# A change to a kernel

A Trainium2 kernel in Tile. Each change is traced through the code before it is run; then its result is given, and at the end why.

## The inputs

From the reference program:

~~~python
D_MODEL = 1024
BATCH = 1
SEQ = 128
DEPTH = 1
DEC_BATCH = 1
DEC_SEQ = 1024
PAST_LEN = 128
GRID_W = 64
GLA_HEADS = 4
GLA_DK = D_MODEL // 16
GLA_DV = D_MODEL // 8
GLA_LOWRANK = 16
GLA_GATE_NORM = 16.0
HGRN_HEADS = 4
HGRN_EXPAND = D_MODEL // 8
HGRN_DV = D_MODEL // 8
GLA_KW = GLA_HEADS * GLA_DK
GLA_VW = GLA_HEADS * GLA_DV
HGRN_KW = HGRN_HEADS * HGRN_EXPAND
HGRN_VW = HGRN_HEADS * HGRN_DV
IN_SIZES = (GLA_KW, GLA_KW, GLA_VW, GLA_VW, 2 * GLA_LOWRANK, HGRN_KW, 2 * HGRN_KW, HGRN_VW, HGRN_VW)
IN_WIDTH = GLA_KW * 2 + GLA_VW * 2 + 2 * GLA_LOWRANK + HGRN_KW * 3 + HGRN_VW * 2
FFN_HIDDEN = ((8 * D_MODEL // 3 + 127) // 128) * 128
CONV_W = 3
CHUNK = 16
EPS = 1e-6
kernel_name = 'hybrid_gla_hgrn2_diffusion_step'
_drawn_inputs = setup_inputs
def setup_inputs(seed: int = 0) -> dict:
    key = jax.random.key(seed)
    ks = jax.random.split(key, 24)
    n = lambda i, shape: jax.random.normal(ks[i], shape, jnp.float32)
    return {
        'x_prompt': n(0, (BATCH, SEQ, D_MODEL)),
        'x_sample': n(1, (DEC_BATCH, DEC_SEQ, D_MODEL)),
        'state_gla': 0.5 * n(2, (DEC_BATCH, DEPTH, 2, GLA_HEADS, GLA_DK, GLA_DV)),
        'state_hgrn': 0.5 * n(3, (DEC_BATCH, DEPTH, 2, HGRN_HEADS, HGRN_EXPAND, HGRN_DV)),
        'c': n(4, (DEC_BATCH, D_MODEL)),
        'c_ctx': n(5, (D_MODEL,)),
        'w_ada': 0.5 * D_MODEL ** -0.5 * n(6, (DEPTH, D_MODEL, 6 * D_MODEL)),
        'b_ada': 0.02 * n(7, (DEPTH, 6 * D_MODEL)),
        'norm1': 1.0 + 0.02 * n(8, (DEPTH, D_MODEL)),
        'norm2': 1.0 + 0.02 * n(9, (DEPTH, D_MODEL)),
        'w_in': D_MODEL ** -0.5 * n(10, (DEPTH, D_MODEL, IN_WIDTH)),
        'w_gla_up': GLA_LOWRANK ** -0.5 * n(11, (DEPTH, 2, GLA_LOWRANK, GLA_KW)),
        'b_gla': 0.1 * n(12, (DEPTH, 2, GLA_KW)),
        'hgrn_lb': 0.5 * n(13, (DEPTH + 1, 2, HGRN_KW)),
        'gla_norm': 1.0 + 0.02 * n(14, (DEPTH, GLA_DV)),
        'hgrn_norm': 1.0 + 0.02 * n(15, (DEPTH, HGRN_DV)),
        'w_out': D_MODEL ** -0.5 * n(16, (DEPTH, D_MODEL, D_MODEL)),
        'w_ffn_up': D_MODEL ** -0.5 * n(17, (DEPTH, D_MODEL, 2 * FFN_HIDDEN)),
        'ffn_conv': (CONV_W * CONV_W) ** -0.5 * n(18, (DEPTH, CONV_W, CONV_W, 2 * FFN_HIDDEN)),
        'b_ffn_conv': 0.02 * n(19, (DEPTH, 2 * FFN_HIDDEN)),
        'w_ffn_down': FFN_HIDDEN ** -0.5 * n(20, (DEPTH, FFN_HIDDEN, D_MODEL)),
        'final_norm': 1.0 + 0.02 * n(21, (D_MODEL,)),
    }
def setup_inputs(seed=0):
    import zlib
    import numpy as np
    out = dict(_drawn_inputs(seed))
    spreads = {}
    factors = {'state_gla': 8.0,
     'state_hgrn': 7.513,
     'norm2': 8.0,
     'gla_norm': 8.0,
     'hgrn_norm': 8.0,
     'b_ffn_conv': 8.0,
     'final_norm': 2.749}
    for name, (base, spread) in spreads.items():
        noise = np.random.default_rng([zlib.crc32(name.encode()), seed]).standard_normal(out[name].shape)
        drawn = base * np.exp(spread * noise) if base else spread * noise
        out[name] = __import__('jax').numpy.asarray(drawn.astype(out[name].dtype))
    for name, factor in factors.items():
        out[name] = (out[name] * factor).astype(out[name].dtype)
    return out
~~~

## The kernel

This version passes the check below. Parts that the changes do not touch are left out, as marked.

~~~python
from contextlib import ExitStack, nullcontext
from itertools import chain
import concourse.bass as bass
import concourse.tile as tile
from concourse import mybir
from concourse._compat import with_exitstack
F32 = mybir.dt.float32
F32R = mybir.dt.float32r
BF16 = mybir.dt.bfloat16
U8 = mybir.dt.uint8
AF = mybir.ActivationFunctionType
ALU = mybir.AluOpType
# ... lines 13 to 15 left out
D = 1024
NS = 1024
NT = 1152
NTILE = 9
KT = 8
BL = 384
# ... lines 22 to 40 left out
def kernel_body(ctx: ExitStack, tc: tile.TileContext, ins, outs, stop=None):
    nc = tc.nc
    y_prompt, y_sample, new_gla, new_hgrn = outs
    def pool(stack, name, bufs, space=None, side=None):
        kw = {} if space is None else {"space": space}
        if side is not None:
# ... lines 47 to 79 left out
    slots = {"w": [wpa], "raw": [rawp], "n": 0, "fixed": None, "raws": [], "hold": False, "held": []}
    def turn(key):
        slots["n"] += 1
        return slots[key][slots["n"] // 2 % len(slots[key])]
    def next_raw():
        slots["raws"].append(slots["raws"].pop(0))
        return slots["raws"][-1]
    def load_w(srcs, shape, eng, high=nc.scalar):
        if slots["fixed"]:
            raw = next_raw()
            hi, lo = slots["fixed"].pop(0)
            slots["fixed"].append((hi, lo))
        else:
            wp = turn("w")
            raw = turn("raw").tile([P] + shape, F32, name="raw", tag="raw")
# ... lines 95 to 105 left out
        if slots["hold"]:
            slots["held"].append(split)
# ... lines 108 to 113 left out
    def reload_w_out(f):
        slots["n"] += 1
# ... lines 116 to 141 left out
    def seq_cols(c):
        seq.append((1, lambda: w_cols(w_in, c, nc.gpsimd)))
    def seq_wide(c):
        seq.append((2, lambda: w_wide(w_in, [c], nc.gpsimd)))
    stored = set()
    def seq_w_out(*fs):
        for f in fs:
            stored.add(len(seq))
            seq.append((1, lambda f=f: split_w_out(f)))
# ... lines 151 to 172 left out
    def held_cols():
        slots["hold"] = True
        w = w_cols(w_in, 3616 + 3 * P, nc.gpsimd)
        slots["hold"] = False
        return w
    seq.append((1, held_cols))
    n_in = len(seq)
    for f in (0, 1, 2, 7):
        seq.append((1, lambda f=f: reload_w_out(f)))
    seq.append((1, lambda: reload_w_out(0)))
# ... lines 183 to 214 left out
    def seq_product(p):
        for j in range(NPAIR):
            seq.append((1, lambda j=j: load_pair(p, j)))
    for p in (1, 2, 6):
        seq_product(p)
    seq.append((0, lambda: split_prompt()))
    for f in range(NHID):
        seq.append((1, lambda f=f: w_rows(w_down, f, nc.vector)))
    for p in (7, 5, 4, 3):
        seq_product(p)
    pos = {"used": 0, "issued": 0, "got": [], "end": n_in + 3, "slots": 3}
    def prefetch_w(limit=99):
        slots = 0
        k = pos["used"]
        while k < pos["end"] and slots + seq[k][0] <= min(limit, pos["slots"]):
            slots += seq[k][0]
            if k >= pos["issued"]:
                pos["got"].append(seq[k][1]())
                pos["issued"] = k + 1
            k += 1
    def next_w():
        prefetch_w()
        while pos["used"] in stored:
            pos["used"] += 1
            prefetch_w()
        pos["used"] += 1
        return pos["got"][pos["used"] - 1]
    def next_ws(n):
        prefetch_w()
        pos["used"] += n
        return pos["got"][pos["used"] - n : pos["used"]]
# ... lines 246 to 305 left out
    col = {}
    for nm, ap, n in (
# ... lines 308 to 312 left out
        ("hgrn_norm", ins["hgrn_norm"], 1),
        ("conv_b", ins["b_ffn_conv"].rearrange("o (k p) -> (o k) p", p=P), 44),
    ):
        nc.scalar.dma_start(vrow[r : r + n, :], ap)
        col[nm] = r
# ... lines 318 to 323 left out
    def rstd_of(sq_pool, x, tag, junk=None):
        if junk is None:
# ... lines 326 to 345 left out
    for i in range(2):
        ps = (ps_a, ps_mm)[i].tile([2 * 32, 512], F32, name="ada", tag=("ada", "mm")[i])
        psA.append(ps)
# ... lines 349 to 370 left out
    prefetch_w(1)
    for t in (3, 4, 5, 0, 1, 2):
        load_x(t)
        if t == 5:
            prefetch_w(2)
# ... lines 376 to 380 left out
    def ada_first(i):
# ... lines 382 to 386 left out
        for v in range(2):
            nc.vector.scalar_tensor_tensor(
# ... lines 389 to 391 left out
                vcol[:, col["norm1"] + 4 * i : col["norm1"] + 4 * i + 4],
# ... lines 393 to 397 left out
    l0 = vcol[:, col["lb"] : col["lb"] + 8]
    l1 = vcol[:, col["lb"] + 8 : col["lb"] + 16]
# ... lines 400 to 409 left out
    def modulate(g, xns, s, b, hi, lo, psum, tpool, lo_eng, each=None, t_act=(), kts=range(KT)):
        for kt in kts:
# ... lines 412 to 416 left out
            parts = [(0, BL, 1)] if g < 2 else [(0, 2 * P, 1), (2 * P, BL, 0)]
            for c0, c1, v in parts:
# ... lines 419 to 427 left out
            for (c0, c1, hp_), (_, _, lp_) in zip(h_, l_):
                nc.scalar.activation(hp_, t[:, c0:c1], AF.Copy)
                split_lo(lo_eng[kt % len(lo_eng)], lp_, t[:, c0:c1], hp_)
            if each is not None:
# ... lines 432 to 450 left out
    for g in (2, 1, 0):
# ... lines 452 to 457 left out
        def lr_part(kt, t):
            parts_lr.append((kt, t))
# ... lines 460 to 462 left out
            while parts_lr:
                kt, t = parts_lr.pop()
                j = kt % 4
                with tc.issue_after(last.ins) if last is not None else nullcontext():
# ... lines 467 to 484 left out
                ((ps_o, "o"), (ps_lv, "lv")),
                tp,
                (nc.vector,) if g == 2 and i == 0 else (nc.gpsimd, nc.vector),
                lr_part,
                (1, 3, 5) if g == 2 else (2, 5),
                range(4 * i, 4 * i + 4),
            )
        lrs = tp.tile([P, BL], F32, name="lrs", tag="lrs", bufs=1)
        nc.scalar.activation(lrs, plr, AF.Copy)
        nc.scalar.dma_start(scr_lr[g], lrs)
        if g == 2:
            wq = next_w()
            first_q[2] = evac(proj_d(wq, 2), "qj", 0.125)
            wk = next_w()
        elif g == 1:
            first_k[2] = evac(proj_d(wk, 2), "kj")
            first_q[1] = evac(proj_d(wq, 1), "qj", 0.125)
        else:
            first_k[1] = evac(proj_d(wk, 1), "kj")
            first_q[0] = evac(proj_d(wq, 0), "qj", 0.125)
            first_k[0] = evac(proj_d(wk, 0), "kj")
    mraw = wap_.tile([P, 7, P], F32, name="mraw", tag="wa")
    nc.sync.dma_start(mraw, ins["masks"])
    nc.vector.tensor_copy(masks, mraw)
    for j in range(0, P, LB):
        nc.vector.tensor_copy(low_masks[j : j + LB], mraw[j : j + LB, 0:NLOW, j : j + LB])
    es0.close()
    s2 = const.tile([P, KT, 2], F32, name="s2")
    b2 = const.tile([P, KT, 2], F32, name="b2")
    gate1, conv_c, last_head, w_late, again = {}, [], [], {}, {}
    vp = pool(es1, "v", 4)
    fbp = pool(es1, "fb", 2)
    kp = pool(es1, "k", 2)
    ktp = pool(es1, "kt", 2)
    mp = pool(es1, "m15", 3)
    stp = pool(es1, "stt", 23)
    qp = pool(es1, "q", 5)
    sp = pool(es1, "s", 8)
    op_ = pool(es1, "on", 3)
    sm = pool(es1, "small", 4)
    BN = [slice(b * BL, (b + 1) * BL) for b in range(3)]
    ORDER = (2, 1, 0)
    T_ORDER = (6, 7, 8, 3, 4, 5, 0, 1, 2)
    def proj_d_steps(w, b, done):
        hi, lo = w
        ps = ps_mm.tile([P, BL], F32, name="mm", tag="mm")
        n = 0
        for kt in range(KT):
            for a, h in ((hi, h1h), (hi, h1l), (lo, h1h)):
                anchor["fill"] = mm(ps, a[:, kt, :], h[kt][b], start=(n == 0), stop=(n == 23))
                n += 1
            if kt == KT - 1:
                done(ps)
            yield 3 * BL
    def proj_t_steps(w, t, done):
        ps = ps_mm.tile([P, 2 * P], F32, name="mm", tag="mm")
        ts_ = slice(t % 3 * P, (t % 3 + 1) * P)
        n = 0
        for kt in range(KT):
            hi, lo = w[kt // 4]
            for h, a in ((h1h, hi), (h1h, lo), (h1l, hi)):
                anchor["fill"] = mm(
                    ps, h[kt][t // 3][:, ts_], a[:, kt % 4, :], start=(n == 0), stop=(n == 23)
                )
                n += 1
            if kt == KT - 1:
                done(ps)
            yield 3 * 2 * P
    def cols_steps(into, nm, scale=1.0):
        w = next_w()
        for b in ORDER:
            def done(ps, b=b):
                into[b] = evac(ps, nm, scale)
            yield from proj_d_steps(w, b, done)
    def v_steps(into):
        w = next_w()
        vs = [vp.tile([P, NTILE, P], F32, name="v", tag="v") for _ in range(2)]
        into.extend(vs)
        for t in T_ORDER:
            def done(ps, t=t):
# ... lines 565 to 573 stand in the diff
                    anchor["sigmoid"] = nc.scalar.activation(g, ps, AF.Sigmoid)
                nc.vector.scalar_tensor_tensor(
                    g, ps, vcol[:, norm_col : norm_col + 1], g, op0=ALU.mult, op1=ALU.mult
                )
                into[b] = g
            yield from proj_d_steps(w, b, done)
    D_COLS, V_COLS = 9 * KT * BL, 3 * NTILE * KT * 2 * P
    class Group:
        pass
    groups = []
    for n in range(6):
        u = Group()
        u.gla = n < 2
        u.hd = n - 2
        u.tau = n
        u.heads = [(0, 64), (64, P)] if u.gla else [(0, P)]
        u.q, u.k, u.f, u.bb = {}, {}, {}, {}
        u.v, u.g = [], [{} for _ in u.heads]
        u.tot, u.res, u.stf, u.stb = {}, {}, {}, {}
# ... lines 593 to 599 stand in the diff
    IN_ORDER = [(half, f) for half in range(2) for f in range(7)]
    placed = []
    BEHIND = {
        "burst": {12: 3, 14: 6, 16: 9, 18: 12, 20: 16, 22: 20},
        "product": {10: 4, 11: 6, 17: 11, 18: 14, 19: 18},
        "keys": {10: 5, 16: 10, 17: 13, 18: 17},
    }
    def behind(kind, n, at):
        if n < 5 or at not in BEHIND[kind]:
            return nullcontext()
        return tc.issue_after(placed[BEHIND[kind][at]].ins)
    def fill_steps():
        early = []
        for f in range(2):
            early.append(qp.tile([P, 2, BL], F32R, name="me", tag="Q"))
            nc.sync.dma_start(early[f].bitcast(F32), scr_merged[0][0][:, f])
        es_h.close()
        late = again["late"] = pool(ctx, "late", 1, side="right")
        mh7 = late.tile([P, 3, 2, BL], F32R, name="mh7", tag="mh7")
        conv_c.append(late.tile([P, 396], F32, name="convc"))
        gate1[1] = late.tile([P, D], F32, name="gate1_1", tag="gate")
        last_head.extend(mh7[:, b] for b in range(3))
        wop = again["wo"] = pool(es_wo, "wo", 1, side="right")
        mht = pool(es_t, "mht", 3, side="right")
        mhs = pool(es_t, "mhs", 1, side="right")
        evp = pool(es_t, "ev", 2, side="right")
        for g in "BC":
            modr[g] = rawp.tile([P, 512], F32, name="modr", tag="raw")
            nc.sync.dma_start(modr[g], scr_mod[g])
        def load_merged(b, p):
            if p < 3:
                t = mht.tile([P, 2, 2, BL], F32R, name="mh", tag="mh")
                nc.sync.dma_start(t.bitcast(F32), scr_merged[p][b])
            else:
                t = mhs.tile([P, 1, 2, BL], F32R, name="mh6", tag="mh6")
                nc.sync.dma_start(t.bitcast(F32), scr_merged[p][b][:, 0:1])
            for i in range(2 if p < 3 else 1):
                assert (2 * p + i, b) in merged_done
            return t
        assert pos["issued"] == pos["used"] + 2
        ws = dict(enumerate(pos["got"][pos["used"] : pos["used"] + 2]))
        pos["used"] += 2
        ms = [None, load_merged(0, 1), load_merged(0, 2)]
        wos = {f: wop.tile([P, 2, D], F32R, name="wo", tag=f"wo{f}") for f in (3, 5, 4, 6)}
        for f in (3, 5, 4):
            held = nc.sync.dma_start(wos[f].bitcast(F32), scr_wo[f])
        with tc.issue_after(held.ins):
            ws[2] = next_w()
        nc.sync.dma_start(wos[6].bitcast(F32), scr_wo[6])
        ms.append(load_merged(0, 3))
        ws.update({f: (t[:, 0, :], t[:, 1, :]) for f, t in wos.items()})
        ada_cols("B", (2, 3), b2)
        ada_cols("C", (0, 1), s2)
        for v in range(2):
            nc.vector.scalar_tensor_tensor(
                s2[:, :, v], s2[:, :, v], one_c[:, 0:1], vcol[:, col["norm2"] : col["norm2"] + 8], op0=ALU.add, op1=ALU.mult
            )
        gate = gate1[1]
        for j in range(2):
            rr = 32 * j + 1
            nc.sync.dma_start(gate[:, j * 512 : (j + 1) * 512], scr_mod["B"][rr : rr + 1, :].to_broadcast([P, 512]))
        for b in range(2):
            if b == 1:
                ms = [load_merged(b, p) for p in range(4)]
            for i in range(3):
                t = 3 * b + i
                xs = flat(vp.tile([P, NTILE, P], F32, name="v", tag="v"))
                nc.sync.dma_start(xs[:, 0:D], x_src(t))
                ts_ = slice(i * P, (i + 1) * P)
                pss = {}
                order = {0: FIRST, 2: LAST}.get(t, IN_ORDER)
                first = {f for half, f in order if (half, f) == next(x for x in order if x[0] == half)}.pop()
                for half, f in order:
                    cs = slice(half * 512, (half + 1) * 512)
                    if f == first:
                        pss[half] = ps_mm.tile([P, 512], F32, name="mm", tag="mm")
                    ps = pss[half]
                    for n, (a, wi) in enumerate(((0, 0), (0, 1), (1, 0))):
                        lhs = early[f][:, a, ts_] if b == 0 and f < 2 else ms[f // 2][:, f % 2, a, ts_]
                        anchor["fill"] = mm(ps, lhs, ws[f][wi][:, cs], start=(f == first and n == 0), stop=(f == 6 and n == 2))
                    placed.append(anchor["fill"])
                    if f == 6:
                        e = evp.tile([P, 512], F32, name="ev", tag="ev")
                        nc.vector.tensor_tensor(e, ps, gate[:, cs], op=ALU.mult)
                        nc.vector.tensor_tensor(e, e, xs[:, cs], op=ALU.add)
                        nc.gpsimd.dma_start(scr_pre[t][:, cs], e)
                    yield 3 * 512
                if t == 0:
                    cv = ins["ffn_conv"].rearrange("o a b (k p) -> (o a b k) p", p=P)
                    cr = flat(vp.tile([P, NTILE, P], F32, name="v", tag="v"))
                    nc.sync.dma_start(
                        cr[0:99, 0:512].rearrange("r (i p) -> r i p", i=4), cv.rearrange("(i r) p -> r i p", i=4)
                    )
                if t == 2:
                    pt = ps_a.tile([P, 512], F32, name="ada", tag="ada").rearrange("p (j n) -> p j n", j=4)
                    for j in range(4):
                        nc.tensor.transpose(pt[:, j, 0:99], cr[0:99, j * P : (j + 1) * P], ident[0:99, 0:99])
                    nc.vector.tensor_copy(conv_c[0].rearrange("p (j n) -> p j n", j=4), pt[:, :, 0:99])
                if t == 4:
                    pos["end"] = n_in + 4
                    w_late.update({f: ws[f] for f in range(1, 7)})
                    w_late[7] = next_w()
    FILL_COLS = 12 * 21 * 512
    REST_COLS = FILL_COLS // 3
    parts = [(v_steps, (groups[0].v,), V_COLS)]
    pairs = {}
    def part_cols(into, nm, scale=1.0):
        parts.append((cols_steps, (into, nm, scale), D_COLS))
    def part_v(into):
        parts.append((v_steps, (into,), V_COLS))
    def part_g(n):
        u = groups[n]
        for i in range(len(u.heads)):
            parts.append((g_steps, (u.g[i], col["gla_norm" if u.gla else "hgrn_norm"]), D_COLS))
    part_cols(groups[1].q, "qj", 0.125)
    part_cols(groups[1].k, "kj")
    part_v(groups[1].v)
    for n in range(2, 6):
        part_g(n - 2)
        m = groups[n]
        for into, nm in ((m.f, "fj"), (m.bb, "bj"), (m.q, "qj")):
            part_cols(into, nm)
# ... lines 722 to 729 stand in the diff
            yield from fn(*args)
    GOALS = [0] + [c * D_COLS for c in (5.5, 11.5, 18.1, 23.7, 28.6)] + [30 * D_COLS + FILL_COLS - REST_COLS]
    wupp = pool(es1, "wup", 1)
    def start_group(u):
        if u.gla:
            u.wup = wupp.tile([P, 2, P], F32, name="wup4", tag="wup")
            nc.sync.dma_start(u.wup, ins["w_gla_up_pad"][u.tau])
            src = [
                ins["state_gla"][0, 0, d, 2 * u.tau : 2 * u.tau + 2].rearrange("h k v -> (h k) v") for d in range(2)
            ]
            u.new = lambda d: new_gla[0, 0, d, 2 * u.tau : 2 * u.tau + 2].rearrange("h k v -> (h k) v")
        else:
            src = [ins["state_hgrn"][0, 0, d, u.hd] for d in range(2)]
            u.new = lambda d: new_hgrn[0, 0, d, u.hd]
        for d, st, c in ((0, u.stf, 0), (1, u.stb, 7)):
            st[c] = stp.tile([P, P], F32, name="st", tag="st")
            nc.sync.dma_start(st[c], src[d])
    def gates(u, b):
        fb = fbp.tile([P, 2, BL], F32, name="fb", tag="fb")
        k = kp.tile([P, 2, BL], F32, name="k", tag="k")
        if u.gla:
            lrs = op_.tile([P, BL], F32, name="lr", tag="on")
            nc.sync.dma_start(lrs, scr_lr[b])
            pss, bcs = [], []
            for d in range(2):
                ps = ps_o.tile([P, BL], F32, name="o", tag="o")
                mm(ps, u.wup[:, d, :], lrs, start=True, stop=True)
                bc = vcol[:, col["b_gla"] + 2 * d + u.tau : col["b_gla"] + 2 * d + u.tau + 1]
                first = nc.scalar.activation(k[:, d, :], ps, AF.Abs, bias=bc)
                pss.append(ps)
                bcs.append(bc)
            with tc.issue_after(first.ins), after("sigmoid"):
                ld = nc.scalar.preload_act_table_set("natural_log_exp_and_others")
            with tc.issue_after(ld.ins):
                for d in range(2):
                    a = k[:, d, :]
                    f = fb[:, 1 - d, :]
                    nc.scalar.activation(a, a, AF.Exp, scale=-1.0)
                    nc.scalar.activation(a, a, AF.Ln, bias=one_c[:, 0:1])
                    nc.vector.tensor_scalar(f, pss[d], bcs[d], 0.0, op0=ALU.add, op1=ALU.min)
                    nc.vector.tensor_tensor(f, f, a, op=ALU.subtract)
                    anchor["exp"] = nc.scalar.activation(f, f, AF.Exp, scale=1.0 / 16.0)
            nc.scalar.activation(k[:, 0, :], u.k[b], AF.Copy)
            nc.vector.tensor_copy(k[:, 1, :], u.k[b])
            return fb, k, u.k[b]
        for i, src in ((1, u.f[b]), (0, u.bb[b])):
            dd = 0 if i == 1 else 1
            oc = om_c[:, 4 * dd + u.hd : 4 * dd + u.hd + 1]
            lc = lb_c[:, 4 * dd + u.hd : 4 * dd + u.hd + 1]
            with after("exp"):
                nc.scalar.activation(fb[:, i, :], src, AF.Sigmoid)
                nc.scalar.activation(k[:, dd, :], src, AF.Sigmoid, scale=-1.0)
            nc.vector.tensor_scalar(fb[:, i, :], fb[:, i, :], oc, lc, op0=ALU.mult, op1=ALU.add)
            nc.vector.tensor_scalar(k[:, dd, :], k[:, dd, :], oc, None, op0=ALU.mult)
        k0 = flat(sp.tile([P, 3, P], F32, name="k0", tag="S"))
        nc.gpsimd.tensor_tensor(k0, k[:, 0, :], k[:, 1, :], op=ALU.add)
        return fb, k, k0
    def levels(u, b, fb, k, k0):
        q = u.q[b]
        Q = qp.tile([P, 2, BL], F32, name="Q", tag="Q")
        Qf_, kf_, ff_ = flat(Q), flat(k), flat(fb)
        nc.vector.tensor_tensor(Q, fb, q.unsqueeze(1).to_broadcast([P, 2, BL]), op=ALU.mult)
        S = [sp.tile([P, 3, P], F32, name="S", tag="S") for _ in u.heads]
        SL = [S_[:, :, 0:LB] for S_ in S]
        u.res[b] = (S, Q)
        def halves(lev):
            return 1 << lev, BL >> (lev + 1)
        def mixed(src, lev):
            h, NB = halves(lev)
            t = mp.tile([P, BL], F32, name="m15", tag="m15")
            nc.scalar.activation(
                aps(t, 0, [[2 * h, NB], [h, 2], [1, h]]), aps(src, 0, [[2 * h, NB], [BL + h, 2], [1, h]]), AF.Copy
            )
            return t
        def update(lev):
            h, NB = halves(lev)
            mix = [[BL + h, 2], [2 * h, NB], [1, h]]
            qm = aps(Qf_, 0, mix)
            nc.vector.tensor_tensor(qm, qm, aps(ff_, 2 * h - 1, [[BL - h, 2], [2 * h, NB], [0, h]]), op=ALU.mult)
            km = aps(kf_, 0, mix)
# ... lines 810 to 814 left out
        def queries(lev, src, i, j, r0, r1):
            c = i * P + j * LB
            if lev < NLOW:
                h = 1 << max(lev, 0)
                if src is not Q:
# ... lines 820 to 824 left out
            return (src[r0:r1, o] if src is Q else src[r0:r1])[:, c : c + w]
        def burst(*parts):
            widths = [LB << max(lev - NLOW, 0) for lev, _, _ in parts]
            pss = [ps_lv.tile([P, 3 * sum(widths)], F32, name="lv", tag="lv") for _ in u.heads]
            strips, at = [], 0
            for w in widths:
                strips.append([ps[:, at : at + 3 * w].rearrange("p (i n) -> p i n", i=3) for ps in pss])
                at += 3 * w
            last = anchor.get("paced")
            with tc.high_priority(offset=BURST_AHEAD):
                for (lev, keys, src), got in zip(parts[::-1], strips[::-1]):
                    for i in range(3):
                        for j in range(P // LB):
                            js = slice(j * LB, (j + 1) * LB)
                            for ps, (r0, r1) in zip(got, u.heads):
                                with tc.issue_after(last.ins) if last is not None else nullcontext():
# ... lines 841 to 849 left out
        def keep(lev, strip):
            for S_, SL_, ps in zip(S, SL, strip):
# ... lines 852 to 863 left out
        for SL_, ps in zip(SL, diag):
# ... lines 865 to 867 left out
        yield last
        for lev in (1, 3, 5):
# ... lines 870 to 872 left out
            yield last
# ... lines 874 to 877 left out
            if lev == 3:
                for S_, SL_ in zip(S, SL):
# ... lines 880 to 885 left out
            yield last
        yield last
    def state_steps(u, b, k):
        tl = u.tot[b]
        for i in (2, 1, 0):
            c = 3 * b + i
            need = [d for d in range(2) if not (d == 0 and c == 7) and not (d == 1 and c == 0)]
            yield "keys", 0
# ... lines 894 to 900 left out
            if u is groups[5] and c in (3, 1):
                anchor["kept", c] = kept
            yield "product", 0
            for d in need:
                for v, (r0, r1) in zip(u.v, u.heads):
# ... lines 906 to 930 left out
    def out_first(u, i, b):
        r0, r1 = u.heads[i]
        S, Q = u.res[b][0][i], u.res[b][1]
# ... lines 934 to 943 left out
    def out_norm(u, po):
        on = (pjp if u is groups[5] else op_).tile([P, 3, P], F32, name="on", tag="pj" if u is groups[5] else "on")
# ... lines 946 to 953 left out
    def out_inter(u, b):
        Q = u.res[b][1]
        pos_ = [ps_o.tile([P, 3, P], F32, name="o", tag="o") for _ in u.heads]
        for j in range(2 if b == 2 else 3):
            c = 3 * b + j
            for d, st in ((1, u.stf[c]), (0, u.stb[c])):
                for po, (r0, r1) in zip(pos_, u.heads):
# ... lines 961 to 969 left out
    def out_scores(u, b, pos_):
        for S_, v, po in zip(u.res[b][0], u.v, pos_):
# ... lines 972 to 977 left out
    def out_second(u, i, b, on):
# ... lines 979 to 983 left out
        if u is groups[5]:
# ... lines 985 to 987 left out
        if u is groups[2] or u is groups[4]:
# ... lines 989 to 998 left out
    def out_steps(u):
        if u.gla:
            for b, (first, second) in enumerate(((7, 9), (10, 12), (15, 17)) if u.tau == 0 else ((9, 11), (12, 14), (15, 17))):
                yield "half", first
                pos_ = out_inter(u, b)
                yield "full", first
                ons = out_scores(u, b, pos_)
                for i, on in enumerate(ons):
                    yield "full", second
                    out_second(u, i, b, on)
            return
        before = None
        for b in range(3):
            yield "full", 3 + b
            on = out_first(u, 0, b)
            if before is not None:
                yield "full", 4 + b
                out_second(*before)
            before = (u, 0, b, on)
        yield "full", 7
        out_second(*before)
    class Steps:
# ... lines 1021 to 1023 left out
        def step(self, kind, slot=99):
            if self.next is None or self.next[0] != kind or self.next[1] > slot:
# ... lines 1026 to 1028 left out
        def drain(self):
            while self.next is not None:
# ... lines 1031 to 1033 left out
    ada_open = []
    def ada_load(spare=False):
        if ada_todo:
            g, kt, half = ada_todo.pop(0)
            if spare:
                piece = flat(vp.tile([P, NTILE, P], F32, name="v", tag="v"))[:, 0:1024]
                piece = piece.rearrange("p (j n) -> p j n", j=4)
            else:
                piece = rawp.tile([P, 4, 256], F32, name="raw", tag="raw")
            n0 = "ABC".index(g) * 2048
            src = w_ada[kt * P : (kt + 1) * P, n0 : n0 + 2048].rearrange("p (j h n) -> p h j n", j=4, h=2)
            nc.sync.dma_start(piece, src[:, half])
            ada_open.append((g, kt, half, piece))
    def ada_product():
        if not ada_open:
            return
        g, kt, half, piece = ada_open.pop(0)
        if kt == 0 and half == 0:
            ada_ps[g] = ps_a.tile([P, 512], F32, name="ada", tag="ada")
        for j in range(4):
            mm(
                ada_ps[g][32 * j : 32 * j + 32, half * 256 : (half + 1) * 256],
                cT[:, kt, :],
                piece[:, j, :],
                start=(kt == 0 and half == 0),
                stop=(kt == KT - 1 and half == 1),
                skip_group_check=True,
            )
        if kt == KT - 1 and half == 1:
            modr[g] = rawp.tile([P, 512], F32, name="modr", tag="raw")
            load_bias("ABC".index(g), g)
            nc.vector.tensor_tensor(modr[g], ada_ps[g], modr[g], op=ALU.add)
            nc.gpsimd.dma_start(scr_mod[g], modr[g])
    def drain(it):
        for _ in it:
            pass
    steps, streamed = all_steps(), 0
    def stream(goal, after):
        nonlocal streamed
        while streamed < goal:
            with tc.issue_after(after.ins) if after is not None else nullcontext():
                got = next(steps, None)
            if got is None:
                return
            streamed += got
    none = Steps(iter(()))
    states, outs_, ready = none, none, None
    for n, u in enumerate(groups):
        if not u.gla:
            u.v = [u.vpair[u.hd % 2]]
        if n == 0:
            start_group(u)
            ready = gates(u, 2)
        if n == 5:
            anchor.pop("paced")
        for bi, b in enumerate(ORDER):
            fb, k, k0 = ready
            lv = levels(u, b, fb, k, k0)
            for slot in range(8):
                at = 8 * bi + slot
                if n == 5 and at in BEHIND["burst"]:
                    anchor["paced"] = placed[BEHIND["burst"][at]]
                last = anchor["mm"] = next(lv)
                if (2, 0, 6) <= (n, bi, slot) < (5, 0, 0) and slot % 2 == 0:
                    with tc.issue_after(last.ins):
                        with tc.high_priority(offset=BURST_AHEAD):
                            ada_product()
                        ada_load(spare=(n, bi) >= (2, 2))
                with tc.issue_after(last.ins):
                    outs_.step("half", at)
                    with behind("product", n, at):
                        states.step("product")
                if slot == 5 and (b > 0 or n < 5):
                    if b > 0:
                        ready = gates(u, b - 1)
                    else:
                        start_group(groups[n + 1])
                        ready = gates(groups[n + 1], 2)
                for part in range(2):
                    with tc.issue_after(last.ins):
# ... lines 1114 to 1122 stand in the diff
                    goal = GOALS[n] + (GOALS[n + 1] - GOALS[n]) * (16 * bi + 2 * slot + part + 1) / 48
                    stream(goal, None if n == bi == 0 else anchor["mm"] if n == 5 else last)
                    if n < 5 and slot % 2 == 0 and part == 1:
                        anchor["paced"] = anchor["fill"]
            drain(lv)
            states.drain()
            states = Steps(state_steps(u, b, k))
        outs_.drain()
        outs_ = Steps(out_steps(u))
    tail = 0
    for it in (states, outs_):
        while it.next is not None:
            it.step(it.next[0])
            tail += 1
            stream(GOALS[6] + min(REST_COLS * tail / 13, REST_COLS - 2 * 3 * 512), anchor["mm"])
    with tc.issue_after(anchor["turned"].ins):
        drain(steps)
    while ada_todo or ada_open:
        ada_load()
        ada_product()
    ran = {}
    def run(eng, fn):
        if ran.get("free"):
            return fn()
        with tc.issue_after(ran[eng].ins) if eng in ran else nullcontext():
            ran[eng] = fn()
    UP0 = ("11", "12", "21", "22", "s1", "s2", "s4", "s3")
    def prepare_up():
        r = {}
        for row in (1, 2):
            t = rawp.tile([P, 2, 512], F32, name="up0", tag="raw")
            for half in range(2):
                nm = f"{row}{half + 1}"
                r[nm] = t[:, half]
                c0 = (row - 1) * HID
                nc.sync.dma_start(
                    r[nm].rearrange("p (k c) -> p k c", k=4),
                    w_up[half * 512 : (half + 1) * 512, c0 : c0 + P].rearrange("(k p) c -> p k c", p=P),
                )
        def split(nm, place, keep):
            hi = fbp.tile([P, 512], F32R, name="up_hi", tag="fb")
            lo = fbp.tile([P, 512], F32R, name="up_lo", tag="fb") if keep else r[place].bitcast(F32R)
            run("act", lambda: nc.scalar.activation(hi, r[place], AF.Copy))
            run("dve", lambda: split_lo(nc.vector, lo, r[place], hi))
            for i, t in enumerate((hi, lo)):
                nc.gpsimd.dma_start(scr_up[i][:, UP0.index(nm)], t.bitcast(F32))
        def in_place(to, a, b, op):
            run("dve", lambda: nc.vector.tensor_tensor(r[to], r[a], r[b], op=op))
        split("22", "22", True)
        split("21", "21", True)
        in_place("22", "21", "22", ALU.add)
        with after(("kept", 3)):
            split("11", "11", True)
        in_place("21", "11", "21", ALU.subtract)
        split("s3", "21", False)
        in_place("11", "22", "11", ALU.subtract)
        split("s1", "22", False)
        split("12", "12", True)
        in_place("12", "12", "11", ALU.subtract)
        split("s2", "11", False)
        with after(("kept", 1)):
            split("s4", "12", False)
    prepare_up()
    es1.close()
    es_t.close()
    modr.clear()
    es_ps1.close()
    wpb = {"h": pool(es_w, "wh2", 1), "l": pool(es_w, "wl2", 1)}
    slots["w"] = [wpb]
    pos.update(end=n_out, slots=2)
    es_ps2 = ExitStack()
    ps_u = pool(es_ps2, "ps_u", 3, PSUM)
    ps_p = pool(es_ps2, "ps_p", 2, PSUM)
    es_e = ExitStack()
    acce = pool(es_e, "acce", 1, side="right")
    accs = {i: acce.tile([P, NT], F32, name=f"acc{i}") for i in (0, 2)}
    es_h2 = ExitStack()
    HB = {"h": {}, "l": {}}
    h2a = pool(es_h2, "h2a", 1, side="right")
    for nm in ("b11", "b21"):
# ... lines 1203 to 1208 left out
    w_late[0] = next_w()
# ... lines 1210 to 1226 left out
    def scaled(kt, v, dst, src, on_act=None):
        if kt % 2 if on_act is None else on_act:
# ... lines 1229 to 1346 left out
        for at in range(n0, n1):
# ... lines 1348 to 1439 left out
    def in_wo(nm, fs):
        for x, f in zip("hl", fs):
# ... lines 1442 to 1494 left out
    def next_slots(now, before22):
        for x in range(4):
            r2, r1 = [now["s1"], before22], [now["s4"], now["21"]]
            new = dict(zip(("21", "22"), r2 if x % 2 == 0 else r2[::-1]))
            new.update(zip(("11", "12"), r1 if x < 2 else r1[::-1]))
            if (new["21"] < new["11"]) == (new["22"] < new["12"]):
                new.update(s1=now["11"], s4=now["s2"], s2=now["12"], s3=now["s3"])
                yield new
    def free_slot(plan):
        return plan[-2]["22"] if len(plan) > 1 else 1
    def last_pairs(plan):
        u = plan[-1]
        free = (set(range(9)) - set(u.values())).pop()
        return [sorted(x) for x in ((u["s1"], free), (u["s4"], u["21"]), (u["11"], u["s2"]), (u["12"], u["s3"]))]
    def plan_slots(plan):
        if len(plan) == NHID:
            return plan if all(b == a + 1 for a, b in last_pairs(plan)) else None
        for new in next_slots(plan[-1], free_slot(plan)):
            got = plan_slots(plan + [new])
            if got:
                return got
    SLOT = plan_slots([dict(zip(("21", "22", "11", "12", "s1", "s4", "s2", "s3"), (6, 7, 4, 0, 3, 8, 2, 5)))])
# ... lines 1517 to 1530 left out
    def split_parts(c, names):
# ... lines 1532 to 1534 left out
        first = {"11": 0, "12": 0, "21": 2, "22": 2, "s1": 0, "s4": 1, "s2": 1, "s3": 3}[names[0]]
        raw = flat(t[:, first : first + len(ss)]) if len(ss) == 2 else flat(at(c, names[0]))
# ... lines 1537 to 1610 left out
        return eng.tensor_tensor(at(1, to), at(1, a), at(1, b), op=op)
# ... lines 1612 to 1616 left out
    second = {}
    def second_hi(*names):
        hi, second[names] = split_parts(1, names)
        run("act", hi)
    def second_lo(*names, eng="pool"):
        run(eng, lambda: second[names](nc.vector if eng == "dve" else nc.gpsimd))
# ... lines 1623 to 1640 left out
    def conv_tiles(c):
        if c < 2:
            ab = (2 * c, 2 * c + 1)
        elif c % 2 == 0:
            ab = (used[c - 2][1], used[c - 1][1])
        else:
            ab = (used[c - 3][0], used[c - 2][0])
        used.append(ab)
        return accs[ab[0]], accs[ab[1]]
    used = []
# ... lines 1651 to 1664 left out
    def sum_copy(i, src):
        sums_todo.append(lambda: nc.gpsimd.dma_start(sums[i], src))
    def sum_add(i, src):
        for q in range(0, P, 32):
            qs = slice(q, q + 32)
            sums_todo.append(lambda qs=qs: nc.gpsimd.dma_start(sums[i][qs], src[qs], accum_op=ALU.add))
# ... lines 1671 to 1681 left out
    def conv_middle(u, ch, acc, ra=0, rb=NROW):
        bc = vcol[:, col["conv_b"] + ch : col["conv_b"] + ch + 1]
# ... lines 1684 to 1708 left out
    def prompt_middle(pp, ch, acc):
        bc = vcol[:, col["conv_b"] + ch : col["conv_b"] + ch + 1]
# ... lines 1711 to 1851 left out
    def second_gate(c):
# ... lines 1853 to 1860 left out
        if sums_todo and c > 0:
            with tc.issue_after(last.ins):
                sums_todo.pop(0)()
        if c % 2 == 1:
            token_sums(c // 2)
    def second_half(c):
        anchor["second"] = second_conv(c)
# ... lines 1868 to 1870 left out
    for c in range(NHID + 1):
# ... lines 1872 to 1875 left out
        if c == 0:
            u[0].append(ps_u.tile([P, NS], F32, name="u", tag="u"))
# ... lines 1878 to 1916 left out
        if c > 0:
# ... lines 1918 to 1920 left out
            u[c].append(ps_u.tile([P, NS], F32, name="u", tag="u"))
# ... lines 1922 to 1958 left out
        else:
            with after("second") if c < 3 else nullcontext():
                nc.vector.tensor_tensor(F[:, 0:512], F[:, 0:512], copies["p1"], op=ALU.add)
                last = nc.vector.tensor_tensor(F[:, 512:NS], F[:, 512:NS], copies["u2"], op=ALU.add)
            if c < 3:
# ... lines 1964 to 1967 left out
                anchor["second"] = last
# ... lines 1969 to 2003 left out
        if c > 0 and c not in FIXED:
            with after("second") if c < 3 else nullcontext():
# ... lines 2006 to 2020 left out
    slots["fixed"] = [tuple(flat(W[k][:, a : a + 2]) for k in "hl") for a, _ in last_pairs(SLOT)]
    slots["fixed"] += [tuple(wpc.tile([P, D], F32R, name=f"w{k}{i}") for k in "hl") for i in range(3)]
    slots["raws"] = [flat(t[:, 2 * i : 2 * i + 2]) for t in (ra, sr) for i in range(2)]
    slots["raws"] += [wpc.tile([P, D], F32, name=f"raw{i}") for i in range(2)]
    pos.update(end=len(seq), slots=6)
# ... lines 2026 to 2064 left out
    def square(t, half, cs=None, to=None):
        fs = cs or HF[half]
        to = half if to is None else to
        junk = ep.tile([P, 512], BF16, name="junk2", tag="junk2")[:, 0 : fs.stop - fs.start]
        nc.scalar.activation(junk, ys[t][:, fs], AF.Square, accum_out=sq[t][:, to : to + 1])
    def finish_root(t, first, parts=None):
        q = sq[t]
        nc.vector.tensor_scalar(q[:, 2:3], q[:, first : first + 1], 1.0 / D, EPS, op0=ALU.mult, op1=ALU.add)
        for i in parts or (1 - first,):
            nc.vector.scalar_tensor_tensor(q[:, 2:3], q[:, i : i + 1], 1.0 / D, q[:, 2:3], op0=ALU.mult, op1=ALU.add)
        nc.gpsimd.tensor_tensor(q[:, 3:4], q[:, 2:3], mhalf[:, 0:1], op=ALU.pow)
        nc.scalar.activation(ys[t][:, HF[first]], ys[t][:, HF[first]], AF.Copy, scale=q[:, 3:4])
    def finish_rest(t, first):
        y, q, last = ys[t], sq[t], 1 - first
# ... lines 2079 to 2082 left out
    def finish(t, first):
        finish_root(t, first)
        finish_rest(t, first)
# ... lines 2086 to 2090 left out
    def product(banks, start, stop, done, tail=0, head=0, beside={}, last=None):
        for js in ([tuple(range(head))] if head else []) + [(j,) for j in range(head, NPAIR - tail)] + ([tuple(range(NPAIR - tail, NPAIR))] if tail else []):
            ws = [next_w() for _ in js] if len(js) == 1 else next_ws(len(js))
            if js[0] in beside:
                beside[js[0]]()
            for i in range(4):
                ts_ = slice(i * P, (i + 1) * P)
                cols = pieces if last and i == 3 and js[-1] == NPAIR - 1 else (slice(0, 512),)
                for cs in cols:
                    for j, w in zip(js, ws):
# ... lines 2101 to 2114 left out
    def copy_bank(into, nm):
        def done(i):
            into[i] = cp.tile([P, 512], F32, name=nm, tag=nm)
            nc.scalar.activation(into[i], xb[i], AF.Copy)
# ... lines 2119 to 2126 left out
    def with_copy(t, half, src, into, op):
        def done(i):
            e = ep.tile([P, 512], F32, name="e", tag="e")
            nc.vector.tensor_tensor(e, src[i], into[i], op=op)
# ... lines 2131 to 2138 left out
    next_w()
    yb = bank(ps_c, "yb")
    for c in range(NHID):
        hi, lo = next_w()
# ... lines 2143 to 2168 left out
    def last_piece(i, cs):
# ... lines 2170 to 2172 left out
        if cs.start:
            with tc.issue_after(added.ins):
                finish_rest(i - 1, 0)
            finish_root(i, 0, parts=(1, 4))
            finish_rest(i, 0)
    product(yb, False, True, first_tokens, tail=5, last=last_piece)
_INS = [
    "x_prompt", "x_sample", "state_gla", "state_hgrn", "c", "c_ctx", "w_ada", "b_ada", "norm1", "norm2",
    "w_in", "w_gla_up", "b_gla", "hgrn_lb", "gla_norm", "hgrn_norm", "w_out", "w_ffn_up", "ffn_conv",
# ... lines 2182 to 2212 left out
def kernel(**inputs):
    import numpy as np
    import concourse.bacc as bacc
    from concourse.bass_utils import run_bass_kernel_spmd as run
# ... lines 2217 to 2219 left out
    arrays["w_gla_up_pad"] = _laid_out(arrays.pop("w_gla_up"))
# ... lines 2221 to 2223 left out
~~~

## The check

Each version is built for the chip and then run in the instruction-level simulator with its race detector on. The run must end, and the outputs must be finite and agree with the reference within bounds. A version can fail by a data race, a semaphore race, a deadlock, NaN or inf, wrong values, a read of memory that it has not written, or a refusal by the build. The simulator fills memory that was never written with NaN and refuses most reads of bytes that still belong to an earlier tile. Tile gives a tile its slot at its first write; tiles of one tag take their slots in the order in which the code first writes them, while other ready work may be reordered; a deadlock over slots is found when the kernel is built.

## Change 1, to the kernel above

~~~diff
--- before.py
+++ after.py
@@ -565,9 +565,18 @@
                 for i in range(2):
                     nc.scalar.activation(vs[i][:, t, :], ps[:, i * P : (i + 1) * P], AF.Copy)
             yield from proj_t_steps(w, t, done)
-    def g_steps(into, norm_col):
-        w = next_w()
-        for b in range(3):
+    def held_splits():
+        while slots["held"]:
+            slots["held"].pop(0)()
+    def last_gates(first, second, norm_col):
+        ws = [next_w(), next_w()]
+        held_splits()
+        for b in (1, 0, 2):
+            for w, into in zip(ws, (first, second)):
+                yield from g_steps(into, norm_col, w, (b,))
+    def g_steps(into, norm_col, w=None, blocks=range(3)):
+        w = w or next_w()
+        for b in blocks:
             def done(ps, b=b):
                 g = new_pj("g")
                 with after("exp"):
@@ -593,7 +602,7 @@
         groups.append(u)
     groups[0].q, groups[0].k = first_q, first_k
     es_wo, es_t = ExitStack(), ExitStack()
-    F_ORDER = (0, 1, 3, 5, 4, 2, 6)
+    F_ORDER = (0, 3, 5, 4, 1, 2, 6)
     FIRST = [(half, f) for f in F_ORDER[:5] for half in range(2)] + [(half, f) for half in range(2) for f in F_ORDER[5:]]
     LAST = [(half, f) for p in ((2, 3), (4, 5)) for half in range(2) for f in p]
     LAST += [(half, f) for half in range(2) for f in (0, 1, 6)]
@@ -722,8 +731,7 @@
         if n % 2 == 0:
             m.vpair = groups[n + 1].vpair = []
             part_v(m.vpair)
-    part_g(4)
-    part_g(5)
+    parts.append((last_gates, (groups[4].g[0], groups[5].g[0], col["hgrn_norm"]), 2 * D_COLS))
     parts.append((fill_steps, (), FILL_COLS))
     def all_steps():
         for fn, args, _ in parts:
@@ -1114,9 +1122,6 @@
                         if part == 0:
                             with behind("keys", n, at):
                                 states.step("keys")
-                            if n == 5:
-                                while slots["held"]:
-                                    slots["held"].pop(0)()
                         outs_.step("full", at)
                         if part == 1:
                             outs_.step("full", at)
~~~

### Trace

1. The diff, hunk by hunk.
 - Hunk 1 adds `held_splits`, which empties `slots["held"]`. It adds `last_gates`, which calls `next_w()` twice, then runs the splits, then alternates two weights over blocks 1, 0, 2. `g_steps` gains `w` and `blocks`. Touched: weight slots, the PSUM tag `mm`, the tiles from `new_pj("g")`.
 - Hunk 2 changes `F_ORDER` from (0, 1, 3, 5, 4, 2, 6) to (0, 3, 5, 4, 1, 2, 6).
 - Hunk 3 replaces `part_g(4)` and `part_g(5)` by one `last_gates` part of the same column count.
 - Hunk 4 removes the split loop that ran in group 5, part 0.

2. Column counts. `D_COLS` = 9·8·384 = 27648 and `V_COLS` = 3·9·8·2·128 = 55296 = 2 `D_COLS`. Parts before the gates: 2+1+1+2 = 6, then 6 for gates 0 to 3, 12 for f, bb and q, and 4 for two v pairs, which is 28. The last gates run from 28 to 30, which matches the 30 in `GOALS`. Both versions yield the same total.

3. Are group 4's gates made before their readers? The new order is g4[1], g5[1], g4[0], g5[0], g4[2], g5[2], each a third of `D_COLS`. Group 5 starts at 28.6. The goal grows by (1.4·27648 + 86016)/48 ≈ 2598 columns per part. g4[0] ends at 29.0, after about 4.3 parts (slot 2). g4[2] ends at 29.67, after about 11.4 parts (slot 5). `out_steps` asks for `out_second` of b=0 at 5, b=1 at 6 and b=2 at 7. Every dictionary entry exists by then.

4. Does the new gate order need more slots of the tile behind `new_pj`? At every column position the number of such tiles created equals the old number, and group 4's gates are last read at slots 5 to 7, after their creation in both orders. The live count at each creation is therefore equal. This closes on the counts.

5. `w = w or next_w()`: the old callers in `part_g` pass two arguments, so they fetch as before. `last_gates` passes tuples, which are truthy. `blocks=range(3)` covers the old blocks. The late-binding closure is covered by `b=b`, and `into` and `w` are arguments of each generator.

6. Prefetch indices. The gate weights of groups 4 and 5 are entries n_in-2 and n_in-1 (the latter is `held_cols`), called w4 and w5. Entries n_in, n_in+1, n_in+2 are reloads r0, r1, r2 of `w_out` rows 0, 1, 2. `pos["slots"]` is 3. The first `next_w()` has used = n_in-2 and covers w4, w5, r0; issued becomes n_in+1. The second has used = n_in-1 and covers w5, r0, r1; issued becomes n_in+2, used becomes n_in. `assert pos["issued"] == pos["used"] + 2` in `fill_steps` holds.

7. Who writes w5, and when? Under `slots["hold"]`, `load_w` does `slots["held"].append(split)`, so the high and low halves of w5 are first written when the split is called. In `last_gates` the call comes after both `next_w()` calls. The first writes thus come in the order w4, r0, r1, w5. In the old code the order was w4, r0, then w5 by the loop in group 5's first part, and r1 only at the second gate part's `next_w()`, after all matmuls of w4.

8. How many weight slots are there? The pool line of `wpa` is left out. Two printed facts fix a count of three pairs. The prefetch window of 3 includes the weight about to be used. At t == 4, `w_late` keeps rows 1 to 6, `next_w()` brings row 7, and row 0 is dropped and loaded again by the extra `reload_w_out(0)` into `wpb`. Rows 3 to 6 sit in `wo`, so the old pool retains rows 1, 2, 7: three entries. A fourth slot would have made the reload of row 0 needless. The body of `reload_w_out` is left out too, but its rows are counted one slot each in this same window.

9. Slots by hand. Before the gates the last q weight holds slot A, w4 slot B. r0 takes C. r1 takes A once the q matmuls end. Now A = r1, B = w4, C = r0. The split of w5 is the fourth first write and finds none free. r0 and r1 are read only in `fill_steps`, whose matmuls come later, so w5 can only take B, after the last matmul of w4.

10. Can w4 finish without w5? `last_gates` runs g4[1] with w4, g5[1] with w5, g4[0] with w4, g5[0] with w5, g4[2] with w4, g5[2] with w5. Each block takes `ps_mm.tile([P, BL], F32, name="mm", tag="mm")`. Tiles of one tag are first written in code order, so the `mm` tile of g4[0] cannot be first written before that of g5[1]. That one needs w5 as its stationary operand. w5 needs B. B is released only after g4[2], behind g5[1] and g5[0]. The chain closes: split of w5 → release of w4 → g4[0] and g4[2] → g5[1] → split of w5.

11. Could reordering break the chain, for example by putting the split before r1's first write? Tag order forbids it: r1 is written in the second `next_w()`, the split afterwards. In the old code w4's three blocks all preceded w5's first block, so even a late r1 waited on matmuls that needed nothing from it.

12. `F_ORDER`: row 1 is now fifth. `FIRST` takes `F_ORDER[:5]` = 0, 3, 5, 4, 1 for both halves, then 2 and 6. f=0 still starts each bank and f=6 still ends it, so the `start` and `stop` flags are right. `early[f]` still serves f below 2. `placed` keeps its length. This move delays r1's reader but frees no slot earlier.

13. Removing the loop in hunk 4 loses no split: the only held entry is w5's, emptied before its first matmul.

14. Weighing. Gate timing, tile counts, flags and indices close. The slot cycle in steps 9 and 10 does not depend on timing and is met by slot assignment while the kernel is built, before any value exists. The remaining doubt is the unprinted pool count, supported by the row 0 reload. The forecast is a deadlock.

Verdict before the run: it deadlocks (chance of passing: 10 in 100).

### Result

The version deadlocked.

~~~text
DeadlockException: Deadlock detected!
Tile wh_8259 (needed by I-8270, InstActivation from kernel.py::104) is waiting for a slot of tag 'wh' (without tag= or offset=, a tile's tag is its name) of pool 'wh' (bufs=3); all of that tag's slots are held by wh_8253, wh_8262, wh_8266.
Tile k_9069 (needed by I-9071, InstActivation from kernel.py::789) is waiting for a slot of tag 'k' (without tag= or offset=, a tile's tag is its name) of pool 'k' (bufs=2); all of that tag's slots are held by k_8241, k_8644.
Tile up0_9690 (needed by I-9691, InstDMACopy from kernel.py::1163) is waiting for a slot of tag 'raw' of pool 'raw' (bufs=2); all of that tag's slots are held by raw_8258, up0_9687.
Tile m15_9059 (needed by I-9060, InstActivation from kernel.py::808) is waiting for a slot of tag 'm15' (without tag= or offset=, a tile's tag is its name) of pool 'm15' (bufs=3); all of that tag's slots are held by m15_8984, m15_8986, m15_8991.
If the tiles on a line above must be live at the same time, raise bufs= for their tag or give some of them another tag.
  line 2226, in kernel: build(nc, {n: (a.shape, mybir.dt.from_np(a.dtype)) for n, a in arrays.items()})
  line 2216, in build: with tile.TileContext(nc, schedule_with_timeline_sim=True) as tc:
~~~

## Trying a fix

Steps 7, 9 and 10 found it: wh_8259 is group 5's held gate weight, and wh_8253, wh_8262, wh_8266 are w4, r0, r1, filling bufs=3. The k, m15 and up0 lines likely follow from it. The split must be traced before the second next_w() writes r1.

~~~diff
--- before.py
+++ after.py
@@ -570,6 +570,7 @@
             slots["held"].pop(0)()
     def last_gates(first, second, norm_col):
-        ws = [next_w(), next_w()]
+        ws = [next_w()]
         held_splits()
+        ws.append(next_w())
         for b in (1, 0, 2):
             for w, into in zip(ws, (first, second)):
~~~

First writes become w4, r0, w5, r1. With three slots, w5 needs only the last q weight's release, so the alternating blocks can run; r1 then waits for w4's last matmul and is read only in fill_steps. Prefetch indices and the assert stay as traced. The remaining risk is a second cycle over left-out pools, such as the gate tiles, or an ordering edge in group 5; the equal tile counts speak against it. Chance of passing: 85 in 100.

The patched version passed the check.

The patch cures the fault for the check; it was not run on a chip. The alternation stays; given up is row 1's early write. False in the forecast: "is read only in fill_steps", since `w_late` also keeps row 1. "w5 needs only the last q weight's release" guessed at left-out `seq` entries. `F_ORDER` was not tested alone.

## Why change 1 failed

The rule comes from the check's text and the message: one tag is first written in code order, and a slot needs a finished holder. Before the change, gate weight 4's three products all preceded gate weight 5's first, and the split loop wrote gate weight 5 ahead of row 1. Row 1 could then wait for gate weight 4's slot without blocking any product that frees it.

On a chip. The build stops while the instructions are being ordered, so no program exists and nothing reaches a chip.

The trace in hindsight. The forecast of a deadlock was right. Steps 9 and 10 decided it, on the write order of step 7. The pool count in step 8 was inferred, because the pool line is left out; the message settles it. Step 9 says "r0 and r1 are read only in `fill_steps`". Row 1 is also kept by `w_late.update({f: ws[f] for f in range(1, 7)})`, as step 8 itself notes, with its later readers left out; its slot is then held longer, and the cycle stands. Step 9 also has gate weight 4 holding a slot before the gates, beside the last q weight; the close tile numbers, with no room for a q weight's 72 matmuls between them, suggest that all four tiles were issued together by the two `next_w()` calls, which leaves the cycle as it is. Step 10's route through tag `mm` is not named by the message, so that link is likely only. Step 4 rests on the left-out `new_pj`; the patched version keeps the new gate order and passes, which bears its conclusion out. The counts recheck: 28 `D_COLS` before the last gates and about 2598 columns per part.

To carry over. When a change makes two weights alternate, or moves a prefetch ahead of a deferred first write, list the first writes of the tag against `bufs` and check that some holder's last reader does not depend on the tile still waiting.
